# A change to a kernel

A Trainium2 kernel in Tile. Each change is traced through the code before it is run; then its result is given, and at the end why.

## The inputs

From the reference program:

~~~python
D_MODEL = 1024
BATCH = 1
SEQ = 256
DEPTH = 1
RWKV_HEADS = 8
RWKV_HD = 64
RWKV_W = RWKV_HEADS * RWKV_HD
DECAY_LORA = 64
ICLR_LORA = 64
VRES_LORA = 32
GATE_LORA = 128
LNX_EPS = 64e-5
SB_HEADS = 8
SB_HD = 64
SB_W = SB_HEADS * SB_HD
SB_BLOCK = 128
MEM_LEN = 256
MEM_HEADS = 4
MEM_HD = 128
MEM_W = MEM_HEADS * MEM_HD
N_BRANCH = 3
BRANCH_W = 512
D_FF = 2816
CONV_W = 3
NORM_EPS = 1e-6
RWKV_SPLITS = (RWKV_W, RWKV_W, RWKV_W, DECAY_LORA, ICLR_LORA, GATE_LORA)
RWKV_COLS = sum(RWKV_SPLITS)
IN_COLS = RWKV_COLS + 3 * SB_W + MEM_W + N_BRANCH * D_MODEL
DEPTH_2 = 2
N_A = DEPTH_2 // 2
N_B = DEPTH_2 - N_A
M_HEADS = 4
M_DQK = 128
M_DV = D_MODEL // M_HEADS
M_CHUNK = 64
M_SPLITS = [M_HEADS * M_DQK, 2 * M_HEADS * M_DQK, 2 * M_HEADS * M_DQK + M_HEADS * M_DV,
            2 * M_HEADS * M_DQK + 2 * M_HEADS * M_DV, 2 * M_HEADS * M_DQK + 2 * M_HEADS * M_DV + M_HEADS]
M_IN = 2 * M_HEADS * M_DQK + 2 * M_HEADS * M_DV + 2 * M_HEADS
A_HEADS = 8
MOBA_TOPK = 3
def setup_inputs(seed=0):
    out = dict(first_inputs(seed))
    for name, value in second_inputs(seed + 1).items():
        if name != "x":
            out[name + "_2"] = value
    return out
def setup_inputs(seed=0):
    import zlib
    import numpy as np
    out = dict(_drawn_inputs(seed))
    spreads = {}
    factors = {'decay_w2': 6.812,
     'iclr_a0': 4.123,
     'k_k': 4.18,
     'k_a': 2.86,
     'lnx_g': 3.355,
     'lnx_b': 8.0,
     'sb_q_norm_g': 6.12,
     'sb_k_norm_g': 5.764,
     'mem_norm_g': 8.0,
     'mem_q_norm_g': 8.0,
     'mem_k_norm_g': 8.0,
     'conv_b': 3.658,
     'a_h_norm_2': 5.182,
     'kv_norm_2': 8.0,
     'k_norm_2': 8.0,
     'b_norm_2': 8.0,
     'b_q_norm_2': 8.0,
     'f_conv_b_2': 6.134}
    for name, (base, spread) in spreads.items():
        noise = np.random.default_rng([zlib.crc32(name.encode()), seed]).standard_normal(out[name].shape)
        drawn = base * np.exp(spread * noise) if base else spread * noise
        out[name] = __import__('jax').numpy.asarray(drawn.astype(out[name].dtype))
    for name, factor in factors.items():
        out[name] = (out[name] * factor).astype(out[name].dtype)
    return out
~~~

## The kernel

This version passes the check below. Parts that the changes do not touch are left out, as marked.

~~~python
import math
from contextlib import ExitStack
import numpy as np
import concourse.bass as bass
import concourse.tile as tile
from concourse import mybir
F32 = mybir.dt.float32
F32R = mybir.dt.float32r
I32 = mybir.dt.int32
AF = mybir.ActivationFunctionType
OP = mybir.AluOpType
AX = mybir.AxisListType
PSUM = bass.MemoryType.PSUM
T = 256
D = 1024
KD = D // 128
# ... lines 17 to 33 left out
def _up(w, gate_first):
    t = _fp(w).reshape(2, NJ, KD, 128, 128)
    if not gate_first:
        t = t[::-1]
    t = t.transpose(1, 0, 2, 3, 4).reshape(-1, KD, 128, 128)
    return np.concatenate([p.reshape(-1, 128, 128) for p in (t[:HEAD, :6], t[:HEAD, 6:], t[HEAD:])], axis=0)
RWKV_ORDER = [12, 13, 4, 5, 6, 7] + [b + p for p in range(4) for b in (0, 8)]
def weight_tiles(i):
    w_in = i["w_in"][0]
    rw = _fp(w_in[:, :1792]).reshape(14, KD, 128, 128)[RWKV_ORDER].reshape(-1, 128, 128)
    kv = i["w_mem_kv"][0].reshape(KD, 128, 8, 128).transpose(0, 2, 1, 3).reshape(-1, 128, 128)
    out = [kv, rw, _tp(w_in[:, 3328:3840]), _tp(w_in[:, 1792:3328])]
    for n in (2, 1, 0):
        g = _fp(w_in[:, 3840 + n * D:3840 + (n + 1) * D]).reshape(KD, KD, 128, 128)
        b = _fp(i["w_branch"][0, n]).reshape(KD, 4, 128, 128)
        out.append(g[0])
        for m in range(KD):
            out += ([g[m + 1]] if m + 1 < KD else []) + [b[m]]
# ... lines 52 to 68 left out
def vec_list(i):
# ... lines 70 to 80 left out
    return [
        ("norm1_g", _cols(i["norm1_g"])), ("mem_norm_g", _cols(i["mem_norm_g"])),
# ... lines 83 to 99 left out
def const_list():
# ... lines 101 to 108 left out
    out.append(("sbmask", np.where(strict, BIG, -BIG)))
    a = np.arange(64)
    st = (a[:, None] < a[None]).astype(np.float64)
    inc = (a[:, None] <= a[None]).astype(np.float64)
    ev = np.concatenate([st, inc], axis=1)
    od = np.concatenate([inc, st], axis=1)
    out.append(("scmask", np.concatenate([np.tile(ev, (2, 1)), np.tile(od, (2, 1))], axis=1)))
# ... lines 116 to 134 left out
def pack(inputs):
# ... lines 136 to 142 left out
    xT = np.ascontiguousarray(i["x"][0].T.reshape(KD, 128, T).transpose(1, 0, 2))
    memT = np.ascontiguousarray(i["mem"][0].T.reshape(KD, 128, T).transpose(1, 0, 2))
    small = np.concatenate([np.concatenate([i["decay_w2"][0], i["iclr_a2"][0]], axis=0), i["gate_g2"][0]], axis=1)
# ... lines 146 to 149 left out
    cst = np.ascontiguousarray(np.concatenate([v for _, v in early], axis=1))
    cst2 = np.ascontiguousarray(np.concatenate([v for _, v in late], axis=1))
    return dict(xT=xT, memT=memT, small=np.ascontiguousarray(small), vecs=vecs, conv=conv, cst=cst, cst2=cst2, wst=wst)
class Ctx:
    pass
def body(tc, a, out, voff, coff, tap=None, upto=99):
    nc = tc.nc
    es = ExitStack()
    V, A, G, PE = nc.vector, nc.scalar, nc.gpsimd, nc.tensor
    cpool = es.enter_context(tc.tile_pool(name="cpool", bufs=1))
    wpool = es.enter_context(tc.tile_pool(name="wpool", bufs=1))
    xpool = es.enter_context(tc.tile_pool(name="xpool", bufs=1))
    spool = es.enter_context(tc.tile_pool(name="spool", bufs=2))
    dpool = es.enter_context(tc.tile_pool(name="dpool", bufs=1, space=bass.MemoryType.DRAM))
# ... lines 164 to 171 left out
        if tap is not None and name in tap:
            nc.sync.dma_start(tap[name], ap)
    first = {}
    class Stream:
# ... lines 176 to 184 left out
                src = wpool.tile([128, 1024], F32, name="wstg", bufs=3)
                nc.sync.dma_start(src, a["wst"][h])
            hi = wpool.tile([128, 1024], F32R, name="whi", bufs=3)
# ... lines 188 to 195 left out
        def fill(self, h):
            while self.nxt <= h:
                self.load(self.nxt)
                self.nxt += 1
        def take(self, n=1):
            h, o = divmod(self.pos, 8)
            self.fill(h + self.ahead)
# ... lines 203 to 208 left out
    W = Stream()
    class Flow:
        n = 0
        chains = []
        def start(self, gen, gap=0):
            c = [self.n + gap, gen]
            self.chains.append(c)
            return c
# ... lines 217 to 225 left out
                    for c in list(self.chains):
                        if c[0] <= self.n:
                            self.step(c)
        def join(self, c):
            while c in self.chains:
                self.step(c)
    flow = Flow()
    warm = cpool.tile([128, 1], F32, name="warm")
    V.memset(warm, 0.0)
    A.activation(warm, warm, AF.Tanh)
    mix = ExitStack()
    mp = mix.enter_context(tc.tile_pool(name="mix1", bufs=1))
    x0 = mp.tile([128, 8, T], F32, name="x0", tag="uv")
    mst = mp.tile([128, 2048], F32, name="mst", tag="rw_bkt")
    mt = mst.rearrange("p (k t) -> p k t", t=T)
    for h in range(3):
        fw = wpool.tile([128, 1024], F32, name="wstg", bufs=3)
        first[h] = fw
    vecs = cpool.tile(list(a["vecs"].shape), F32, name="vecs")
    cst = cpool.tile(list(a["cst"].shape), F32, name="cst")
    small = cpool.tile([128, 1024], F32, name="small")
    for q in range(4):
        o = slice(q % 2 * 512, q % 2 * 512 + 512)
        nc.sync.dma_start(first[q // 2][:, o], a["wst"][q // 2][:, o])
        nc.sync.dma_start(mt[:, 2 * q:2 * q + 2], a["memT"][:, 2 * q:2 * q + 2])
# ... lines 251 to 263 stand in the diff
    def con(n):
        o, w = coff[n]
        return cst[:, o:o + w]
    ident = con("ident")
    ones = cpool.tile([128, 1], F32, name="ones")
    V.memset(ones, 1.0)
    wz = mp.tile([128, 512], mybir.dt.bfloat16, name="wz", tag="t2", bufs=2)
    G.memset(wz, 0.0)
    def split(h, l, src, scale=None):
        if scale is None:
            A.activation(h, src, AF.Copy)
            V.tensor_tensor(l, src, h.bitcast(F32), op=OP.subtract)
        else:
            A.activation(h, src, AF.Identity, scale=scale, bias=0.0)
            V.scalar_tensor_tensor(l, src, scale, h.bitcast(F32), op0=OP.mult, op1=OP.subtract)
    def x8(name, slot):
        return xpool.tile([128, 2048], F32R, name=name, tag="x8" + slot, bufs=1)
    class Pair:
        def __init__(self, name, slots, mk=x8):
            self.h = mk(name + "h", slots[0])
            self.l = mk(name + "l", slots[1])
            self.H = self.h.rearrange("p (k t) -> p k t", t=T)
            self.L = self.l.rearrange("p (k t) -> p k t", t=T)
    class Half:
        def __init__(self, name, slot):
            t = x8(name, slot)
            v = t.rearrange("p (s k t) -> p s k t", s=2, t=T)
            self.H, self.L = v[:, 0], v[:, 1]
    def mm3(o, X, k, w, start, stop, **kw):
        hi, lo = w
        xh, xl = X.H[:, k], X.L[:, k]
        PE.matmul(o, hi, xh, start=start, stop=False, **kw)
        PE.matmul(o, hi, xl, start=False, stop=False, **kw)
        PE.matmul(o, lo, xh, start=False, stop=stop, **kw)
    def fp_tile(o, X, kn=KD):
        for k in range(kn):
            mm3(o, X, k, W.take(), k == 0, k == kn - 1)
            flow.tick()
    def fp_pairs(X, n, evac, kn=KD, first=0):
        for i in range(first, n, 2):
            ps = ps_acc()
            m = min(2, n - i)
            for j in range(m):
                fp_tile(ps[:, j * T:(j + 1) * T], X, kn)
            evac(i, m, ps.rearrange("p (j t) -> p j t", t=T))
    def tp_groups(X, *groups):
        for k in range(KD):
            for po in groups:
                hi, lo = W.take(4)
                for tt in range(2):
                    s = slice(tt * 128, (tt + 1) * 128)
                    PE.matmul(po[tt], X.H[:, k, s], hi, start=(k == 0), stop=False)
                    PE.matmul(po[tt], X.L[:, k, s], hi, start=False, stop=False)
                    PE.matmul(po[tt], X.H[:, k, s], lo, start=False, stop=(k == KD - 1))
                flow.tick(4)
    def tp_group(X):
        po = [ps_acc(), ps_acc()]
        tp_groups(X, po)
        return po
    def rsqrt(v, n, name, E=V, out=None):
        c = "r" if name[:2] == "rw" else "x"
        w = spool.tile([128, 4 * n], F32, name=name + "w", tag=f"nw{n}{c}")
        y, t, z, p = [w[:, i * n:(i + 1) * n] for i in range(4)]
        c1 = 0.703952253 * 0.375
        E.tensor_scalar(y.bitcast(I32), v.bitcast(I32), -0.5, float(0x5F1FFFF9), op0=OP.mult, op1=OP.add)
        E.tensor_tensor(t, y, y, op=OP.mult)
        E.tensor_tensor(t, t, v, op=OP.mult)
        E.tensor_scalar(t, t, -c1, c1 * 2.38924456, op0=OP.mult, op1=OP.add)
        E.tensor_tensor(z, t, y, op=OP.mult)
        E.tensor_tensor(t, z, z, op=OP.mult)
        y = out if out is not None else y
        if E is G:
            E.tensor_tensor(t, t, v, op=OP.mult)
            E.tensor_scalar(t, t, 64.0 / 9, -5.0 / 3, op0=OP.mult, op1=OP.add)
            E.tensor_tensor(p, t, t, op=OP.mult)
            E.tensor_scalar(p, p, 20.0 / 9, None, op0=OP.add)
            E.tensor_tensor(y, p, z, op=OP.mult)
        else:
            E.scalar_tensor_tensor(t, t, 64.0 / 9, v, op0=OP.mult, op1=OP.mult)
            E.scalar_tensor_tensor(p, t, -10.0 / 3, t, op0=OP.add, op1=OP.mult)
            E.scalar_tensor_tensor(y, p, 5.0, z, op0=OP.add, op1=OP.mult)
        return y
    class Stats:
        def __init__(self, name, E=V):
            self.name, self.E = name, E
            self.acc = None
            self.n = 0
        def add(self, x2):
            sq = spool.tile([128, 2, T], F32, name="st_sq", tag="st_sq", bufs=2)
            A.activation(sq, x2, AF.Square)
            if self.acc is None:
                self.acc = sq
            elif self.n == 1:
                n = spool.tile([128, 2, T], F32, name="st_acc", tag="st_acc", bufs=1)
                self.E.tensor_tensor(n, self.acc, sq, op=OP.add)
                self.acc = n
            else:
                (self.E if self.n < 3 else V).tensor_tensor(self.acc, self.acc, sq, op=OP.add)
            self.n += 1
        def __getattr__(self, n):
            if n in ("rs", "ev"):
                self._rows()
            elif n in ("bc", "bc2"):
                self._spread()
            else:
                raise AttributeError(n)
            return self.__dict__[n]
        def _rows(self):
            nm = self.name
            p = ps_m("st_ps")
            V.tensor_tensor(self.acc[:, 0], self.acc[:, 0], self.acc[:, 1], op=OP.add)
            for tt in range(2):
# ... lines 376 to 382 stand in the diff
            pb = ps_m("st_pb")
            for tt in range(2):
                PE.transpose(pb[:, tt * 128:(tt + 1) * 128], self.rs[:, tt:tt + 1].to_broadcast([128, 128]), ident)
# ... lines 386 to 392 stand in the diff
            sq = mp.tile([128, 512], F32, name="hsq", tag="t2", bufs=2)
            A.activation(sq, po[tt], AF.Square)
            V.tensor_reduce(ss[:, tt * nh:(tt + 1) * nh], sq.rearrange("p (h d) -> p h d", d=w), axis=AX.X, op=OP.add)
        v = spool.tile([128, 2 * nh], F32, name=name + "hv", tag=f"hv{nh}")
# ... lines 397 to 403 stand in the diff
        V.tensor_tensor(qn.rearrange("p (h d) -> p h d", d=w), po[tt].rearrange("p (h d) -> p h d", d=w),
                        rs[:, tt * nh:(tt + 1) * nh].unsqueeze(2).to_broadcast([128, nh, w]), op=OP.mult)
        return qn
    psum_tr = None
    def tok_to_feat(qn, dst, tt, gain):
        p = (psum_tr or ps_m)("tr")
        for j in range(4):
            PE.transpose(p[:, j * 128:(j + 1) * 128], qn[:, j * 128:(j + 1) * 128], ident)
        A.activation(dst[:, :, tt * 128:(tt + 1) * 128], p.rearrange("p (j t) -> p j t", t=128), AF.Identity,
                     scale=gain, bias=0.0)
    s4tag = dict(mkT="s4a", mv="s4b", mqT="s4c", sqT="s4d", skT="s4e", sv="s4b", macc0="s4c", macc1="s4a")
    def s4(name):
# ... lines 416 to 422 stand in the diff
        for tt in range(2):
            tok_to_feat(qn[tt], dst, tt, gain)
    def v_tok(po, st, dst):
        for tt in range(2):
# ... lines 427 to 441 stand in the diff
    for _ in range(10):
        PE.matmul(pw, wz[:, 0:128], wz, start=True, stop=True)
    W.fill(0)
    sm = Stats("sm")
    XM = Pair("xm", "ab")
    for k in range(KD):
        split(XM.H[:, k], XM.L[:, k], mt[:, k], vec("mem_norm_g", k))
        if k % 2:
# ... lines 450 to 464 stand in the diff
    pre = cpool.tile([128, 28], F32, name="pre")
    V.tensor_scalar(pre[:, 0:4], vec("k_k", 0, 4), -1.0, None, op0=OP.mult)
    V.tensor_scalar(pre[:, 4:8], vec("k_a", 0, 4), 0.5, None, op0=OP.mult)
    V.tensor_scalar(pre[:, 8:12], vec("k_a", 0, 4), -0.5, 1.0, op0=OP.mult, op1=OP.add)
    V.tensor_scalar(pre[:, 12:26], vec("mu", 0, 14), -1.0, 1.0, op0=OP.mult, op1=OP.add)
    V.memset(pre[:, 26:27], 0.5)
    V.memset(pre[:, 27:28], C_LD)
    gains = cpool.tile([128, 4], F32, name="gains")
    V.tensor_scalar(gains[:, 0:1], vec("sb_q"), 64 ** -0.5, None, op0=OP.mult)
    V.tensor_scalar(gains[:, 1:2], vec("mem_q"), 128 ** -0.5, None, op0=OP.mult)
    V.tensor_scalar(gains[:, 2:3], vec("qn_tail"), 128 ** -0.5, None, op0=OP.mult)
    lr = mp.tile([128, 2, T], F32, name="lr", tag="s4e")
    G.memset(lr[64:128, 0], 0.0)
    G.memset(lr[0:64, 1], 0.0)
    sgl = mp.tile([128, T], F32, name="sgl")
    def shift(ps2, tiles, dsts):
        n = len(tiles)
        m = mp.tile([128, 2, T + 1], F32, name="rw_m", tag="r2", bufs=4)
        G.memset(m[:, :, 0:1], 0.0)
        for j in range(n):
            A.activation(m[:, j, 1:], ps2[:, j], AF.Identity, scale=vec("mu", tiles[j]), bias=0.0)
            o = 12 + tiles[j]
            V.scalar_tensor_tensor(dsts[j], ps2[:, j], pre[:, o:o + 1], m[:, j, 0:T], op0=OP.mult, op1=OP.add)
    krv = {}
# ... lines 489 to 492 left out
    def rw_evac(i, m, ps2):
# ... lines 494 to 503 left out
        for t_ in tl:
            hf, j = t_ % 4 // 2, t_ // 4 * 2 + t_ % 2
            krv[t_] = krt[hf][:, j]
            ds.append(krv[t_])
        shift(ps2, tl, ds)
    def rw_norms():
        pst = ps_r("rw_pst")
        for p in range(4):
            sx = mp.tile([128, T], F32, name="rw_sq", tag="r2", bufs=4)
            A.activation(sx, krv[4 + p], AF.Square, scale=vec("k_k", p))
            for tt in range(2):
                PE.matmul(pst[:, 4 * p + 2 * tt:4 * p + 2 * tt + 2], sx[:, tt * 128:(tt + 1) * 128], con("bones2"),
                          start=True, stop=True)
        v = spool.tile([128, 16], F32, name="rw_v", bufs=1)
        V.tensor_scalar(v, pst[:, 0:16], 1e-24, None, op0=OP.max)
        return rsqrt(v, 16, "rwk")
    def rw_prep(p, rs, SC, BK, UV, wc):
# ... lines 521 to 524 left out
        at, cum, kk, sx, kp, ld = [f[:, i * T:(i + 1) * T] for i in range(6)]
        wt = f[:, 5 * T:].rearrange("p (c t) -> p c t", t=65)
        pu = ps_r("rw_pu")
        PE.matmul(pu, small[:, cs], lr.rearrange("p a t -> p (a t)"), start=True, stop=True)
        pb = ps_r("rw_pb")
        rx = mp.tile([128, 4, 64], F32, name="rw_rx", tag="r2", bufs=4)
        A.activation(rx, rs[:, 4 * p:4 * p + 4].unsqueeze(2).to_broadcast([128, 4, 64]), AF.Copy)
# ... lines 532 to 535 left out
        A.activation(ld, ld, AF.Identity, scale=C_LD, bias=pre[:, 27:28])
        A.activation(at, pu[:, T:2 * T], AF.Tanh, scale=0.5, bias=half_w0[:, 4 + p:5 + p])
        V.tensor_tensor_scan(cum, con("reset"), ld, 0.0, op0=OP.mult, op1=OP.add)
        G.memset(wt[:, :, 0:1], 1.0)
        A.activation(wt[:, :, 1:], cum.rearrange("p (c t) -> p c t", t=64), AF.Exp)
        iw = cum
        A.activation(iw, cum, AF.Exp, scale=-1.0)
        G.tensor_copy(wc[:, p], wt[:, :, 64])
        V.scalar_tensor_tensor(kk, pk, pre[:, p:p + 1], pb[:, 0:T], op0=OP.mult, op1=OP.mult)
        A.activation(sx, at, AF.Identity, scale=pre[:, 4 + p:5 + p], bias=pre[:, 8 + p:9 + p])
        V.tensor_tensor(kp, sx, pk, op=OP.mult)
        V.scalar_tensor_tensor(sx, pr, vec("r_k", p), kp, op0=OP.mult, op1=OP.mult)
        V.scalar_tensor_tensor(at, at, 1.0, kk, op0=OP.add, op1=OP.mult)
        def ch(x_, par):
            return x_[par * 64:(par + 1) * 64].rearrange("p (c t) -> p c t", t=64)
        for par in range(2):
# ... lines 552 to 557 left out
        yield 16
        PE.matmul(pb[:, T:2 * T], con("bones"), sx, start=True, stop=True)
# ... lines 560 to 564 left out
            PE.transpose(pv4[:, c], kf[:, w - 64:w + 64], ident)
        PE.transpose(pv4[0:64, 0], pv[:, 192:256], ident)
        A.activation(UV[64:128, p, :, 0, :], pv4[64:128, :, 0:64], AF.Copy)
        A.activation(UV[0:64, p, 0:3, 1, :], pv4[0:64, 1:4, 64:128], AF.Copy)
        A.activation(UV[0:64, p, 3, 1, :], pv4[0:64, 0, 64:128], AF.Copy)
        V.tensor_tensor(krt[hf][:, 4 + q], pb[:, T:2 * T], pv, op=OP.mult)
    def rw_scores(p, SC, BK, BA, RB, BKT):
        scm = con("scmask").rearrange("p (a t) -> p a t", t=128)
        both = [f("rw_ps").rearrange("p (c t) -> p c t", t=128) for f in (ps_r, ps_m)]
        for c in range(4):
            for par in range(2):
                s = slice(par * 64, (par + 1) * 64)
                PE.matmul(both[par][:, c], BK[s, p, c], SC[s, p, c, par], start=True, stop=True)
        for par in range(2):
            s = slice(par * 64, (par + 1) * 64)
            o = slice((1 - par) * 64, (2 - par) * 64)
            ps3 = both[par]
            V.tensor_tensor(BA[s, p], ps3[s, :, s], scm[s, par, None, s].to_broadcast([64, 4, 64]), op=OP.mult)
            V.tensor_tensor(RB[s, p], ps3[s, :, o], scm[s, par, None, o].to_broadcast([64, 4, 64]), op=OP.mult)
            V.tensor_tensor(SC[o, p, :, par], ps3[o], scm[o, par, None].to_broadcast([64, 4, 128]), op=OP.mult)
        ps = ps_r("rw_pt")
        for c in range(4):
            PE.transpose(ps[:, c * 128:(c + 1) * 128], BK[:, p, c], ident)
        A.activation(BKT[:, p], ps.rearrange("p (c t) -> p c t", t=128), AF.Copy)
    def run_rwkv():
# ... lines 590 to 597 stand in the diff
        wc = mp.tile([128, 4, 4], F32, name="rw_wc")
        G.memset(UV, 0.0)
        while em.i < 6:
            yield 1
        yield 12
        rs = rw_norms()
# ... lines 604 to 610 stand in the diff
        X = [krt[h][:, 0:2].rearrange("p a (c t) -> p (a c) t", t=64) for h in range(2)]
        Z = mp.tile([128, 16, 64], F32, name="rw_z")
        for h in range(2):
            G.memset(X[h], 0.0)
        G.memset(Z, 0.0)
        nb = mp.tile([128, 16, 16], F32, name="rw_nb", tag="r2", bufs=4)
        xb = mp.tile([128, 16, 16], F32, name="rw_xb", tag="r2", bufs=4)
        tb = mp.tile([128, 15, 15], F32, name="rw_tb", tag="r2", bufs=4)
        xc = mp.tile([128, 16, 16], F32, name="rw_xc", tag="r2", bufs=4)
        G.memset(xb, 0.0)
        G.memset(xb.rearrange("p i j -> p (i j)")[:, 0:256:17], 1.0)
        BAu = BA.rearrange("p q c t -> p (q c) t")
        dn = dpool.tile([8, 16, 16, 16], F32, name="dn")
        dz = dpool.tile([2, 8, 16, 16, 16], F32, name="dz")
        blk = [(slice(64 * (b // 4) + 16 * (b % 4), 64 * (b // 4) + 16 * (b % 4) + 16),
                slice(16 * (b % 4), 16 * (b % 4) + 16)) for b in range(8)]
        for b, (r, j) in enumerate(blk):
            nc.sync.dma_start(dn[b].rearrange("u i j -> i u j"), BAu[r, :, j])
        nc.sync.dma_start(nb, dn.rearrange("b u i j -> (b u) i j"))
        for t in range(1, 16):
            tv = tb[:, 0:t, 0:t]
            V.tensor_tensor(tv, xb[:, 0:t, 0:t].rearrange("p s j -> p j s"),
# ... lines 633 to 646 stand in the diff
            ps = ps_r(name).rearrange("p (u t) -> p u t", t=64)
            for u in range(8):
                for par in range(2):
                    s = slice(par * 64, (par + 1) * 64)
                    PE.matmul(ps[s, u], l[s, u], r[s, u], start=True, stop=True)
            return ps
        for b in (16, 32):
            mk = con(f"lvl{b}")[:, None, :].to_broadcast([128, 8, 64])
            tms = []
            for h in range(2):
                tm = mp.tile([128, 8, 64], F32, name="rw_tm", tag="r2", bufs=4)
                V.tensor_tensor(tm, mm("rw_lt", Bu[h], X[h]), mk, op=OP.mult)
                tms.append(tm)
            for h in range(2):
                yield 4
                pz = mm("rw_lz", tms[h], Zu[h])
                if b != 32:
                    px = mm("rw_lx", Zu[h], tms[h])
                    V.tensor_tensor(X[h], X[h], px, op=OP.add)
                V.tensor_tensor(Zu[h], Zu[h], pz, op=OP.add)
            yield 4
        Y = krt[0][:, 0:4].rearrange("p c (q v) -> p c q v", v=64)
        Sw = None
        for c in range(4):
            pp = ps_r("rw_pp")
# ... lines 672 to 679 left out
            yield 8
# ... lines 681 to 688 left out
            yield 8
            if c < 3:
# ... lines 691 to 707 left out
                if c < 2:
                    Sw = mp.tile([128, 4, 64], F32, name="rw_sw", bufs=1)
                    wb = wc[:, :, c + 1:c + 2].to_broadcast([128, 4, 64])
                    for par in range(2):
                        s = slice(par * 64, (par + 1) * 64)
                        G.tensor_tensor(Sw[s], UV[s, :, c + 1, par], wb[s], op=OP.mult)
            for q in range(4):
                for par in range(2):
                    s = slice(par * 64, (par + 1) * 64)
                    o = slice((1 - par) * 64, (2 - par) * 64)
                    PE.matmul(pp4[o, q, par], RB[s, q, c], UV[s, q, c, par], start=False, stop=True,
                              skip_group_check=True)
            A.activation(Y[64:128, c], pp4[64:128, :, 0], AF.Copy)
            V.tensor_copy(Y[0:64, c], pp4[0:64, :, 1])
            yield 8
        Yf = Y.rearrange("p c q v -> p (c q) v")
        mean = spool.tile([128, 16], F32, name="rw_mean", bufs=1)
        V.tensor_reduce(mean, Yf, axis=AX.X, op=OP.add)
        V.tensor_scalar(mean, mean, 1.0 / 64, None, op0=OP.mult)
        V.tensor_tensor(Yf, Yf, mean.unsqueeze(2).to_broadcast([128, 16, 64]), op=OP.subtract)
        sqy = krt[1][:, 0:4].rearrange("p a (q v) -> p (a q) v", v=64)
        A.activation(sqy, Yf, AF.Square)
        var = spool.tile([128, 16], F32, name="rw_var", bufs=1)
        V.tensor_reduce(var, sqy, axis=AX.X, op=OP.add)
        V.tensor_scalar(var, var, 1.0 / 64, LNX_EPS, op0=OP.mult, op1=OP.add)
# ... lines 733 to 739 stand in the diff
            pyv = py.rearrange("p (q t) -> p q t", t=T)
            for q in range(2):
                for c in range(4):
                    for par in range(2):
                        s = slice(par * 64, (par + 1) * 64)
                        o = slice((1 - par) * 64, (2 - par) * 64)
                        PE.matmul(pyv[s, q, c * 64:(c + 1) * 64], Y[:, c, 2 * hf + q], ident[:, o], start=True,
                                  stop=True)
            pg = ps_r("rw_pg")
            for q in range(2):
                p = 2 * hf + q
                PE.matmul(pg[:, q * T:(q + 1) * T], small[:, 512 + p * 128:512 + (p + 1) * 128], sgl, start=True,
                          stop=True)
            yo = yo_[:, 2 * hf:2 * hf + 2]
            for q in range(2):
                p = 2 * hf + q
                A.activation(yo[:, q], pyv[:, q], AF.Identity, scale=vec("lnx_g", p), bias=vec("lnx_b", p))
            V.tensor_tensor(yo, yo, krt[hf][:, 4:6], op=OP.add)
            V.tensor_tensor(yo, yo, pg.rearrange("p (q t) -> p q t", t=T), op=OP.mult)
            dbg(f"ya{hf}", yo)
            split(YA.H[:, 2 * hf:2 * hf + 2], YA.L[:, 2 * hf:2 * hf + 2], yo)
            yield 6
    class Emit:
        i = 0
    em = Emit()
    def rw_proj(n):
        for _ in range(0, n, 2):
            ps = ps_acc()
            for j in range(2):
                fp_tile(ps[:, j * T:(j + 1) * T], X1)
# ... lines 770 to 772 left out
    ca = flow.start(run_rwkv())
    rw_proj(14)
    def me_scores(h):
        ps = ps_m("me_s")
        ps2 = ps.rearrange("p (a m) -> p a m", m=T)
        mx = spool.tile([128, 2], F32, name="me_mx")
        sm_ = spool.tile([128, 2], F32, name="me_sm")
        pr_ = mp.tile([128, 2, T], F32, name="me_p", tag="t2", bufs=2)
        for tt in range(2):
            PE.matmul(ps2[:, tt], feat["mqT"][:, h, tt * 128:(tt + 1) * 128], feat["mkT"][:, h], start=True, stop=True)
        V.tensor_reduce(mx, ps2, axis=AX.X, op=OP.max, negate=True)
        for tt in range(2):
            A.activation(pr_[:, tt], ps2[:, tt], AF.Exp, bias=mx[:, tt:tt + 1], accum_out=sm_[:, tt:tt + 1])
        V.reciprocal(sm_, sm_)
        V.tensor_tensor(pr_, pr_, sm_.unsqueeze(2).to_broadcast([128, 2, T]), op=OP.mult)
        return pr_
    def memory(po):
        yield from qk_feat(po, None, 4, gains[:, 1:2], "mqT")
        YM = done["yM"] = Half("yM", "a")
        yield 4
        nxt = me_scores(0)
        for h in range(4):
            yield 8
            pr_ = nxt
            pt = ps_m("me_t")
            pt2 = pt.rearrange("p (m t) -> p m t", t=T)
            for mt_ in range(2):
                for tt in range(2):
                    PE.transpose(pt2[:, mt_, tt * 128:(tt + 1) * 128], pr_[:, tt, mt_ * 128:(mt_ + 1) * 128], ident)
            pT = mp.tile([128, 2, T], F32, name="me_pT", bufs=1)
            A.activation(pT, pt2, AF.Copy)
            if h < 3:
                nxt = me_scores(h + 1)
            yield 4
            po_ = ps_m("me_o")
            for mt_ in range(2):
                PE.matmul(po_[:, :T], mv[:, mt_, h * 128:(h + 1) * 128], pT[:, mt_], start=(mt_ == 0), stop=(mt_ == 1))
            split(YM.H[:, h], YM.L[:, h], po_[:, :T])
            dbg(f"ym{h}", YM.H[:, h].bitcast(F32))
        yield 4
    def sticks():
        YB = done["yB"] = Half("yB", "e")
        ehl = mp.tile([128, 4, 384], F32R, name="sb_e", tag="f1")
# ... lines 816 to 824 stand in the diff
                    s = slice(par * 64, (par + 1) * 64)
# ... lines 826 to 859 stand in the diff
    csk = flow.start(qk_feat(pk, None, 8, vec("sb_k"), "skT"))
    sv = s4("sv").rearrange("p a t -> p (a t)").rearrange("p (a c) -> p a c", c=512)
    v_tok(tp_group(X1), None, sv)
    flow.join(csk)
    cb = flow.start(sticks())
    mh = [s4("macc0"), s4("macc1")]
    macc = [mh[m // 4][:, m % 4] for m in range(KD)]
    XO = Pair("xo", "ae")
    for n, chain, Yn in ((2, cm, "yM"), (1, cb, "yB"), (0, ca, "yA")):
        def gate(m):
            pg = ps_acc()
            fp_tile(pg[:, 0:T], X1)
            g = mp.tile([128, T], F32, name="gt", bufs=2)
            A.activation(g, pg[:, 0:T], AF.Tanh, scale=0.5)
            return pg, g
        nxt = gate(0)
        for m in range(KD):
            pg, g = nxt
            if m + 1 < KD:
                nxt = gate(m + 1)
            flow.join(chain)
            fp_tile(pg[:, T:2 * T], done[Yn], 4)
            if n == 2:
                V.scalar_tensor_tensor(macc[m], g, 1.0, pg[:, T:2 * T], op0=OP.add, op1=OP.mult)
# ... lines 884 to 886 left out
            if n == 0:
                split(XO.H[:, m], XO.L[:, m], macc[m], 0.5)
    def residual(X, gains_next, snext, Xn, kn=KD, two=False):
# ... lines 890 to 893 left out
        def after_tile(m):
            for g_, Xo in zip(gains_next, Xn):
                split(Xo.H[:, m], Xo.L[:, m], xt[:, m], vec(g_, m))
            if snext is not None and m % 2:
                snext.add(xt[:, m - 1:m + 1])
        if two:
            ps = [ps_acc() for _ in range(4)]
            for kh in range(2):
                for m in range(KD):
                    o = ps[m // 2][:, m % 2 * T:(m % 2 + 1) * T]
                    for k in range(4 * kh, 4 * kh + 4):
                        mm3(o, X, k, W.take(), k == 0 and m % 2 == 0, k == kn - 1, skip_group_check=True)
                    if kh == 1 and m % 2 == 1:
                        evac(m - 1, 2, ps[m // 2].rearrange("p (j t) -> p j t", t=T))
        elif isinstance(X, list):
            for m in range(KD):
                ps = ps_acc()
                for k in range(kn):
                    hi, lo = W.take()
                    PE.matmul(ps, hi, X[k].rearrange("p s t -> p (s t)"), start=(k == 0), stop=False,
                              skip_group_check=True)
                    PE.matmul(ps[:, 0:T], lo, X[k][:, 0], start=False, stop=(k == kn - 1), skip_group_check=True)
# ... lines 916 to 918 left out
        else:
            for m in range(KD):
                ps = ps_acc()
                fp_tile(ps[:, :T], X, kn)
                evac(m, 1, ps.rearrange("p (j t) -> p j t", t=T))
    xtile = xpool.tile([128, 2048], F32, name="xt", tag="x8c", bufs=1)
    xt = xtile.rearrange("p (k t) -> p k t", t=T)
    for k in range(0, KD, 2):
        nc.gpsimd.dma_start(xt[:, k:k + 2], a["xT"][:, k:k + 2])
    s2 = Stats("s2", G)
# ... lines 929 to 932 left out
    def ffn(X, st, cname, gains_next, snext, Xn_f):
# ... lines 934 to 942 left out
        for b in range(3):
            u = fp.tile([128, 2, T + 2], F32, name=f"ffu{b}")
            G.memset(u[:, :, 0:2], 0.0)
            ub.append(u)
        def evac(i, m, ps2):
            j = i // 2
            u = ub[j % 3]
            V.tensor_tensor(u[:, :, 2:], ps2, st.bc2, op=OP.mult)
# ... lines 951 to 959 left out
            split(Y[j][:, 0], Y[j][:, 1], th)
        ps = [ps_acc() for _ in range(HEAD // 2)]
        for ks in (range(6), range(6, KD)):
            for i in range(HEAD):
                for k in ks:
                    mm3(ps[i // 2][:, i % 2 * T:(i % 2 + 1) * T], X, k, W.take(), k == 0 and i % 2 == 0, k == KD - 1,
                        skip_group_check=True)
                if ks[-1] == KD - 1 and i % 2:
                    evac(i - 1, 2, ps[i // 2].rearrange("p (j t) -> p j t", t=T))
        fp_pairs(X, 2 * NJ, evac, first=HEAD)
# ... lines 970 to 973 left out
    s3 = Stats("s3", G)
# ... lines 975 to 977 left out
    mp = mix.enter_context(tc.tile_pool(name="mix2", bufs=1))
# ... lines 979 to 984 left out
    V.tensor_tensor(gi, pgt[0:4, :T], s3.bc[0:4], op=OP.mult)
    V.tensor_tensor(gf, pgt[32:36, :T], s3.bc[32:36], op=OP.mult)
    V.tensor_scalar(gi, gi, vec("gate_b", 0)[0:4], None, op0=OP.add)
    V.tensor_scalar(gf, gf, vec("gate_b", 1)[0:4], None, op0=OP.add)
    ge = mp.tile([4, T], F32, name="ml_ge")
    A.activation(ge, gf, AF.Abs)
    A.activation(ge, ge, AF.Exp, scale=-1.0)
    A.activation(ge, ge, AF.Ln, bias=1.0)
    V.scalar_tensor_tensor(gf, gf, 0.0, ge, op0=OP.min, op1=OP.subtract)
    gB = mp.tile([4, T], F32, name="ml_gB")
    V.tensor_tensor_scan(gB, ones_row(tc, mp, V), gf, 0.0, op0=OP.mult, op1=OP.add)
# ... lines 996 to 1001 left out
    A.activation(rows[:, 1], rows[:, 1], AF.Exp)
    V.tensor_scalar(rows[:, 2], gM, -1.0, None, op0=OP.mult)
    gcol = mp.tile([128, 3, 2, 4], F32, name="ml_gcol")
    pc = ps_m("ml_pc")
    pcv = pc[:, 0:24].rearrange("p (r a h) -> p r a h", r=3, h=4)
# ... lines 1007 to 1011 left out
    def qk_evac(nm, c_):
        dst = mp.tile([128, 4, T], F32, name=nm)
        qk[nm] = dst
# ... lines 1015 to 1020 left out
    for h in range(4):
# ... lines 1022 to 1028 left out
        A.activation(dm, dm, AF.Exp)
        dms.append(dm)
    for h in range(4):
        pz = ps_m("ml_s")
        PE.matmul(pz[:, 0:256], qk["ml_k"][:, h, 0:128], qk["ml_q"][:, h], start=True, stop=True)
        PE.matmul(pz[:, 256:384], qk["ml_k"][:, h, 128:256], qk["ml_q"][:, h, 128:256], start=True, stop=True)
        V.tensor_tensor(dms[h], dms[h], pz[:, :384], op=OP.mult)
    vx = mp.tile([128, 2, 4, 257], F32, name="ml_v")
    G.memset(vx[:, :, :, 256:257], 1.0)
    so = mp.tile([128, KD, T], F32, name="ml_so")
# ... lines 1039 to 1043 left out
    V.tensor_scalar(hn_half, vec("h_norm", 0, 8), 0.5, None, op0=OP.mult)
    def gated(h):
# ... lines 1046 to 1052 left out
        for k in (2 * h, 2 * h + 1):
            split(XH.H[:, k], XH.L[:, k], so[:, k], hn_half[:, k:k + 1])
# ... lines 1055 to 1058 left out
    for g in range(2):
        po = tp_group(X3)
        for tt in range(2):
            A.activation(vx[:, tt, 2 * g:2 * g + 2, 0:256], po[tt].rearrange("p (h d) -> p h d", d=256), AF.Identity,
                         scale=s3.rs[:, tt:tt + 1], bias=0.0)
# ... lines 1064 to 1077 left out
        den = spool.tile([128, 2, 2], F32, name="ml_den")
        V.scalar_tensor_tensor(den, hd[:, hs], -1.0, hd[:, hs], op0=OP.mult, op1=OP.max)
        V.tensor_tensor(den, den, gcol[:, 1].rearrange("p a h -> p h a")[:, hs], op=OP.max)
        V.tensor_scalar(den, den, 1e15, None, op0=OP.min)
        V.scalar_tensor_tensor(den, den, EPS, den, op0=OP.mult, op1=OP.mult)
        vv = spool.tile([128, 4], F32, name="ml_vv")
        V.scalar_tensor_tensor(vv, hv[:, hs].rearrange("p h a -> p (h a)"), 1.0 / 256, den.rearrange("p h a -> p (h a)"),
                               op0=OP.mult, op1=OP.add)
        rs = rsqrt(vv, 4, "mlr")
        for i in range(4):
            h, tt = 2 * g + i // 2, i % 2
            A.activation(hnum[:, h, tt], hnum[:, h, tt], AF.Identity, scale=rs[:, i:i + 1], bias=0.0)
    fp_pairs(X3, 8, o_evac)
    s4_ = Stats("s4", G)
# ... lines 1092 to 1095 left out
    s5 = Stats("s5", G)
    XQ, XK = ffn(X4, s4_, "conv1", ["b_norm", "kv_norm"], s5, lambda: [Pair("xq", "de"), Pair("xk", "ab")])
    dbg("b2f", xt)
    mix = ExitStack()
    mp = mix.enter_context(tc.tile_pool(name="mix3", bufs=1))
    mbmask = mp.tile([128, 384], F32, name="mbmask")
    nc.sync.dma_start(mbmask, a["cst2"][:, 384:768])
    rope = con("rope").rearrange("p (a c) -> p a c", a=2)
    def rot_feat(X, rotg, tail, name):
        po = tp_group(X)
        rs = head_rs(po, 4, s5.ev, name)
        dst = mp.tile([128, 4, T], F32, name=name, bufs=2)
        for tt in range(2):
            qn = normed(po, tt, rs, 4, name + "n")
# ... lines 1110 to 1124 left out
    def mb_qk(g):
        qk_[g] = (rot_feat(XQ, vec("qn_rot", 0, 32), gains[:, 2:3], "mb_q"),
                  rot_feat(XK, vec("kn_rot", 0, 32), vec("kn_tail"), "mb_k"))
    def mb_scores(g):
        qT, kT = qk_[g]
        for h in range(4):
# ... lines 1131 to 1135 left out
            mx = spool.tile([128, 2], F32, name="mb_mx")
            V.tensor_reduce(mx[:, 0:1], sc[:, 0:128], axis=AX.X, op=OP.max, negate=True)
            V.tensor_reduce(mx[:, 1:2], sc[:, 128:384], axis=AX.X, op=OP.max, negate=True)
            sm_ = spool.tile([128, 2], F32, name="mb_sm")
            A.activation(sc[:, 0:128], sc[:, 0:128], AF.Exp, bias=mx[:, 0:1], accum_out=sm_[:, 0:1])
            A.activation(sc[:, 128:384], sc[:, 128:384], AF.Exp, bias=mx[:, 1:2], accum_out=sm_[:, 1:2])
# ... lines 1142 to 1150 left out
    def mb_values(g):
        po = tp_group(XK)
        vt = mp.tile([128, 2, 512], F32, name="mb_v", bufs=2)
        for tt in range(2):
            A.activation(vt[:, tt], po[tt], AF.Identity, scale=s5.rs[:, tt:tt + 1], bias=0.0)
        for h in range(4):
            pT = pTs[g, h]
            po_ = ps_r("mb_o")
            hs = slice(h * 128, (h + 1) * 128)
            PE.matmul(po_[:, 0:256], vt[:, 0, hs], pT[:, 0:256], start=True, stop=False, skip_group_check=True)
            PE.matmul(po_[:, 128:256], vt[:, 1, hs], pT[:, 256:384], start=False, stop=True, skip_group_check=True)
            split(XA.H[:, 4 * g + h], XA.L[:, 4 * g + h], po_[:, :T])
# ... lines 1163 to 1168 left out
    s6 = Stats("s6", G)
# ... lines 1170 to 1174 left out
    for k in range(KD):
# ... lines 1176 to 1181 left out
def kernel(**inputs):
# ... lines 1183 to 1195 left out
    o = nc.dram_tensor("out_0_dram", (128, KD, T), F32, kind="ExternalOutput").ap()
# ... lines 1197 to 1201 left out
~~~

## The check

Each version is built for the chip and then run in the instruction-level simulator with its race detector on. The run must end, and the outputs must be finite and agree with the reference within bounds. A version can fail by a data race, a semaphore race, a deadlock, NaN or inf, wrong values, a read of memory that it has not written, or a refusal by the build. The simulator fills memory that was never written with NaN and refuses most reads of bytes that still belong to an earlier tile. Tile gives a tile its slot at its first write; tiles of one tag take their slots in the order in which the code first writes them, while other ready work may be reordered; a deadlock over slots is found when the kernel is built. The race detector takes semaphore waits and drains, with what follows from them, as order. Queue order serves between TensorE's matmuls and transposes, except in the row-tile case below; on another engine it does not order a compute instruction's write after an earlier compute instruction's read, whatever the distance. It also counts as data races, when nothing orders them, two engines on one PSUM bank and 32-partition quadrant, reads included; two matmuls from different row tiles of one tiling mode into one bank and quadrant; and two Pool instructions in which different Q7 cores both read or both write the same 16 partitions, the cores being counted from each operand's start partition. A wait on an engine's compute instruction covers its earlier compute instructions. Most reads of SBUF or PSUM bytes last written under another tensor's name are refused, padding included.

## Change 1, to the kernel above

~~~diff
--- before.py
+++ after.py
@@ -251,13 +251,11 @@
         if q == 0:
             nc.scalar.dma_start(vecs, a["vecs"])
     nc.sync.dma_start(first[2], a["wst"][2])
+    W.fill(3)
     nc.sync.dma_start(x0[:, 0:4], a["xT"][:, 0:4])
-    W.fill(3)
+    W.fill(4)
     nc.sync.dma_start(x0[:, 4:8], a["xT"][:, 4:8])
     nc.sync.dma_start(cst[:, 0:128], a["cst"][:, 0:128])
-    W.fill(4)
-    nc.sync.dma_start(cst[:, 128:], a["cst"][:, 128:])
-    nc.sync.dma_start(small, a["small"])
     def vec(n, k=0, w=1):
         o = voff[n][0] + k
         return vecs[:, o:o + w]
@@ -376,7 +374,7 @@
                 PE.matmul(p[:, tt:tt + 1], self.acc[:, 0, tt * 128:(tt + 1) * 128], ones[:, 0:1], start=True, stop=True)
             self.v = spool.tile([128, 2], F32, name=nm + "_v", tag="st_v", bufs=4)
             V.tensor_scalar(self.v, p[:, 0:2], 1.0 / D, EPS, op0=OP.mult, op1=OP.add)
-            self.rs = rsqrt(self.v, 2, nm, G, spool.tile([128, 2], F32, name=nm + "_rs", tag="st_rs", bufs=4))
+            self.rs = rsqrt(self.v, 2, nm, V if nm == "s1" else G, spool.tile([128, 2], F32, name=nm + "_rs", tag="st_rs", bufs=4))
             self.ev = spool.tile([128, 2], F32, name=nm + "_ev", tag="st_ev", bufs=4)
             V.tensor_scalar(self.ev, self.v, EPS, None, op0=OP.mult)
         def _spread(self):
@@ -386,7 +384,7 @@
             self.bc = spool.tile([128, T], F32, name=self.name + "_bc", tag="st_bc", bufs=2)
             A.activation(self.bc, pb[:, :T], AF.Copy)
             self.bc2 = self.bc[:, None, :].to_broadcast([128, 2, T])
-    def head_rs(po, nh, ev, name):
+    def head_rs(po, nh, ev, name, E=V):
         w = 512 // nh
         ss = spool.tile([128, 2 * nh], F32, name=name + "ss", tag=f"hss{nh}")
         for tt in range(2):
@@ -397,7 +395,7 @@
         for tt in range(2):
             s = slice(tt * nh, (tt + 1) * nh)
             V.tensor_scalar(v[:, s], ss[:, s], 1.0 / w, EPS if ev is None else ev[:, tt:tt + 1], op0=OP.mult, op1=OP.add)
-        return rsqrt(v, 2 * nh, name)
+        return rsqrt(v, 2 * nh, name, E)
     def normed(po, tt, rs, nh, name):
         w = 512 // nh
         qn = mp.tile([128, 512], F32, name=name, tag="qn", bufs=2)
@@ -416,7 +414,7 @@
         return mp.tile([128, 4, T], F32, name=name, tag=s4tag[name])
     feat = {}
     def qk_feat(po, st, nh, gain, name):
-        rs = head_rs(po, nh, st and st.ev, name)
+        rs = head_rs(po, nh, st and st.ev, name, G)
         dst = feat[name] = s4(name)
         qn = [normed(po, tt, rs, nh, name + "n") for tt in range(2)]
         yield 24
@@ -427,15 +425,26 @@
             A.activation(dst[:, tt], po[tt], AF.Identity, scale=st.rs[:, tt:tt + 1] if st else 1.0, bias=0.0)
         return dst
     def x1_chain():
-        yield 28
+        yield 16
+        s1.add(x0[:, 0:2])
+        s1.add(x0[:, 2:4])
+        yield 8
+        s1.add(x0[:, 4:6])
+        s1.add(x0[:, 6:8])
+        yield 4
         sm._rows()
+        yield 12
+        s1._rows()
         yield 8
-        s1._rows()
-        yield 12
         s1._spread()
-        for k in range(KD):
-            V.scalar_tensor_tensor(x0[:, k], x0[:, k], vec("norm1_g", k), s1.bc, op0=OP.mult, op1=OP.mult)
-            split(X1.H[:, k], X1.L[:, k], x0[:, k])
+        with tc.high_priority():
+            for k in range(KD):
+                V.scalar_tensor_tensor(x0[:, k], x0[:, k], vec("norm1_g", k), s1.bc, op0=OP.mult, op1=OP.mult)
+                split(X1.H[:, k], X1.L[:, k], x0[:, k])
+        yield 4
+        nc.sync.dma_start(cst[:, 128:], a["cst"][:, 128:])
+        yield 8
+        nc.sync.dma_start(small, a["small"])
     order = ExitStack()
     order.enter_context(tc.manual_schedule(engines={mybir.EngineType.PE}))
     pw = ps_r("warm_ps")
@@ -450,15 +459,12 @@
             sm.add(mt[:, k - 1:k + 1])
     s1 = Stats("s1")
     X1 = Pair("x1", "cd")
-    for k in range(0, KD, 2):
-        s1.add(x0[:, k:k + 2])
-    x1c = flow.start(x1_chain())
+    flow.start(x1_chain())
     pmk, pmv = [ps_r(), ps_r()], [ps_acc(), ps_acc()]
     tp_groups(XM, pmk, pmv)
     mv = s4("mv").rearrange("p a t -> p (a t)").rearrange("p (a c) -> p a c", c=512)
     v_tok(pmv, sm, mv)
     flow.start(qk_feat(pmk, sm, 4, vec("mem_k"), "mkT"))
-    flow.join(x1c)
     half_w0 = cpool.tile([128, 8], F32, name="half_w0")
     V.tensor_scalar(half_w0, vecs[:, voff["w0"][0]:voff["w0"][0] + 8], 0.5, None, op0=OP.mult)
     C_LD = -0.5 * math.exp(-0.5)
@@ -590,8 +596,8 @@
         SC = mp.tile([128, 4, 4, 2, 128], F32, name="rw_sc")
         bk_ = xpool.tile([128, 2048], F32, name="rw_bk", tag="x8e", bufs=1)
         BK = bk_.rearrange("p (q c t) -> p q c t", q=4, c=4)
-        ba_ = mp.tile([128, 1536], F32, name="rw_ba", tag="sbt")
-        BA = ba_[:, 0:1024].rearrange("p (q c t) -> p q c t", q=4, c=4)
+        ba_ = mp.tile([128, 1024], F32, name="rw_ba")
+        BA = ba_.rearrange("p (q c t) -> p q c t", q=4, c=4)
         RB = mp.tile([128, 4, 4, 64], F32, name="rw_rb")
         UV = mp.tile([128, 4, 4, 2, 64], F32, name="rw_uv", tag="uv")
         BKT = mp.tile([128, 4, 4, 128], F32, name="rw_bkt")
@@ -604,7 +610,7 @@
         for p in range(4):
             while em.i < 8 + 2 * p:
                 yield 1
-            yield 4
+            yield 8
             yield from rw_prep(p, rs, SC, BK, UV, wc)
             yield 8
             rw_scores(p, SC, BK, BA, RB, BKT)
@@ -633,14 +639,14 @@
                             nb[:, 0:t, t][:, None, :].to_broadcast([128, t, t]), op=OP.mult)
             V.tensor_reduce(xb[:, t, 0:t], tv, axis=AX.X, op=OP.add)
         V.tensor_copy(xc, xb.rearrange("p i j -> p j i"))
-        for w, sb in ((1, xc), (0, xb)):
+        for w, sb in ((0, xb), (1, xc)):
             nc.sync.dma_start(dz[w].rearrange("b u i j -> (b u) i j"), sb)
+        for h in range(2):
+            for b, (r, j) in enumerate(blk):
+                nc.sync.dma_start(X[h][r, :, j], dz[0, b, 8 * h:8 * h + 8].rearrange("u i j -> i u j"))
         for b, (r, j) in enumerate(blk):
             nc.sync.dma_start(Z[r, :, j], dz[1, b].rearrange("u i j -> i u j"))
-        for b, (r, j) in enumerate(blk):
-            for h in range(2):
-                nc.sync.dma_start(X[h][r, :, j], dz[0, b, 8 * h:8 * h + 8].rearrange("u i j -> i u j"))
-        yield 64
+        yield 72
         Bu = [BAu[:, 8 * h:8 * h + 8] for h in range(2)]
         Zu = [Z[:, 8 * h:8 * h + 8] for h in range(2)]
         def mm(name, l, r):
@@ -733,7 +739,7 @@
         rs = rsqrt(var, 16, "rwg")
         V.tensor_tensor(Yf, Yf, rs.unsqueeze(2).to_broadcast([128, 16, 64]), op=OP.mult)
         YA = done["yA"] = Half("yA", "b")
-        yield 24
+        yield 32
         yo_ = mp.tile([128, 4, T], F32, name="rw_yo", tag="rw_bkt")
         for hf in range(2):
             py = ps_r("rw_py")
@@ -816,9 +822,12 @@
         eh, el = ehl[:, 0:2], ehl[:, 2:4]
         negtri = mp.tile([128, 128], F32R, name="sb_nt")
         A.activation(negtri, con("negtri"), AF.Copy)
-        for p in range(4):
-            ze = mp.tile([128, 4, 384], F32, name="sb_ze", tag="sbt")
-            z, e = ze[:, 0:2], ze[:, 2:4]
+        flow.join(cm)
+        ze = xpool.tile([128, 2048], F32, name="sb_ze", tag="x8b", bufs=1)[:, 0:1536].rearrange("p (a t) -> p a t", a=4)
+        zo = [mp.tile([128, 512], F32, name=f"sb_zo{i}", tag="t2", bufs=2) for i in range(2)]
+        zs = [[ze[:, 0], ze[:, 1]], [t_[:, 0:384] for t_ in zo]]
+        e = ze[:, 2:4]
+        def logits(p):
             pz = [ps_m("sb_z") for _ in range(2)]
             for tt in range(2):
                 for par in range(2):
@@ -826,34 +835,43 @@
                     PE.matmul(pz[par][:, tt * 256:256 + tt * 128], feat["skT"][s, p, tt * 128:(tt + 1) * 128],
                               feat["sqT"][s, p, tt * 128:], start=True, stop=True)
             for par in range(2):
-                V.tensor_tensor(z[:, par], pz[par][:, :384], con("sbmask"), op=OP.min)
-            A.activation(e, z, AF.Abs)
+                z = zs[p % 2][par]
+                V.tensor_tensor(z, pz[par][:, :384], con("sbmask"), op=OP.min)
+                A.activation(e[:, par], z, AF.Abs)
             A.activation(e, e, AF.Exp, scale=-1.0)
             A.activation(e, e, AF.Ln, bias=1.0)
-            V.scalar_tensor_tensor(e, z, 0.0, e, op0=OP.max, op1=OP.add)
+            for par in range(2):
+                V.scalar_tensor_tensor(e[:, par], zs[p % 2][par], 0.0, e[:, par], op0=OP.max, op1=OP.add)
             split(eh, el, e)
-            yield 20
+        logits(0)
+        for p in range(4):
+            yield 16 if p else 20
             for par in range(2):
+                z = zs[p % 2][par]
                 pc = ps_m("sb_c")
                 PE.matmul(pc[:, 0:384], negtri, eh[:, par], start=True, stop=False, skip_group_check=True)
                 PE.matmul(pc[:, 0:384], negtri, el[:, par], start=False, stop=False, skip_group_check=True)
                 for x_ in (eh, el):
                     PE.matmul(pc[:, 128:256], negtri[:, 0:1].to_broadcast([128, 128]), x_[:, par, 256:384], start=False,
                               stop=(x_ is el), skip_group_check=True)
-                V.tensor_tensor(z[:, par], z[:, par], pc[:, :384], op=OP.add)
-            A.activation(z, z, AF.Exp)
-            yield 8
+                V.tensor_tensor(z, z, pc[:, :384], op=OP.add)
+                A.activation(z, z, AF.Exp)
+            yield 4
+            if p < 3:
+                logits(p + 1)
+            yield 4
             po_ = ps_m("sb_o")
             for par in range(2):
                 s = slice(par * 64, (par + 1) * 64)
                 h = 2 * p + par
-                PE.matmul(po_[s, 0:256], sv[:, 0, h * 64:(h + 1) * 64], z[:, par, 0:256], start=True, stop=False,
+                z = zs[p % 2][par]
+                PE.matmul(po_[s, 0:256], sv[:, 0, h * 64:(h + 1) * 64], z[:, 0:256], start=True, stop=False,
                           skip_group_check=True)
-                PE.matmul(po_[s, 128:256], sv[:, 1, h * 64:(h + 1) * 64], z[:, par, 256:384], start=False, stop=True,
+                PE.matmul(po_[s, 128:256], sv[:, 1, h * 64:(h + 1) * 64], z[:, 256:384], start=False, stop=True,
                           skip_group_check=True)
             split(YB.H[:, p], YB.L[:, p], po_[:, :T])
             dbg(f"yb{p}", YB.H[:, p].bitcast(F32))
-            yield 4
+        yield 4
     cm = flow.start(memory(tp_group(X1)))
     flow.start(qk_feat(tp_group(X1), None, 8, gains[:, 0:1], "sqT"))
     pk = tp_group(X1)
~~~

### Trace

1. Hunks in order.
   - Prologue: `W.fill(3)` and `W.fill(4)` move ahead of the `x0` loads; the loads of `cst[:, 128:]` and `small` leave.
   - `_rows`: `rsqrt` goes to Vector for s1.
   - `head_rs` takes `E`; `qk_feat` passes `G`.
   - `x1_chain`: new yields, the s1 adds inside, priority around the X1 splits, then the two removed loads. `flow.join(x1c)` goes.
   - `rw_ba`: own tag, [128,1024].
   - Yields 4→8, 64→72, 24→32; the `dz`, X and Z DMAs are reordered.
   - `sticks`: `ze` in x8b, `zo` in two t2 slots, logits one pair ahead, `flow.join(cm)` first.

2. Prologue. Could a moved fill block `x0`? The fourth and fifth `wstg` tiles (3 buffers) need the conversions of loads 0 and 1, whose sources are `first[0]` and `first[1]`. A later `whi` tile waits for matmuls on XM, which come from `memT`. None of these needs `x0`. The inside of `load` is left out. The waits visible here form no cycle.

3. Late `cst[:, 128:]` and `small`: is a column read before it is written? The chain starts just before `tp_groups(XM, pmk, pmv)`, which ticks 8·2·4 = 64. With a first step at tick 1, the resumptions fall at 17, 25, 29, 41, 49, 53 and 61. With steps only at multiples of 4, they fall at 20, 28, 32, 44, 52, 56 and 64. So `cst` is written by 56 and `small` by 64. Inside that window the PE uses `ident` (columns 0:128, still loaded in the prologue) and `ones`. The first printed readers of the rest are `con("bones2")` in `rw_norms`, after `while em.i < 6`, and `small[:, cs]` in `rw_prep`; both come later, in `rw_proj`.

4. The removed join: who writes X1 before `rw_proj(14)` reads it? The splits are traced at tick 49 or 52, inside the 64, so every X1 half is written before the first `fp_tile(..., X1)`. `x0` shares tag "uv" with UV, and `G.memset(UV, 0.0)` is traced in `run_rwkv`, after the splits. `tc.high_priority()` is not defined in the printed lines; it wraps only Vector and Scalar work, whose data dependencies remain.

5. Stats slots. `st_acc` has one buffer, and `st_sq` two. The second s1 add needs `st_acc`, held by sm until `sm._rows()`. That is traced at 29, after the s1 adds at 17 and 25. Does `sm._rows` wait on s1? It reads sm's accumulator, a PSUM tile and `ones`; its PE work follows the warm-up matmuls on `wz` and matmuls on XM only. It can run, it frees `st_acc`, and the s1 sums follow.

6. `rsqrt`. On `G` the operands are `v`, columns of `w` and, for Stats, the `out` tile, all SBUF; the PSUM reads in `head_rs` stay on Scalar. The Trainium skill says GpSimd cannot access PSUM, and no operand breaks that. Values: (t−5/3)²+20/9 = t²−10t/3+5, the Vector form. All these instructions span 128 partitions from 0, so each Q7 core stays on its own 16.

7. `rw_ba`: 6 KiB of tag "sbt" leave and 4 KiB arrive, so mix1 shrinks. The view covers the whole 1024 columns, as 4·4·64.

8. DMA order. `xb` goes to `dz[0]` and `xc` to `dz[1]`; X reads `dz[0, b, 8h:8h+8]` and Z reads `dz[1, b]`, the same pairing as before. Memsets of X and Z precede in code under the same names, so Tile orders the DMA writes after them.

9. x8b now carries XM.l, then `ze`, then YA. If YA were first written before `ze`, `ze` would wait for the yA branch, which comes after the join on sticks: a cycle. Count from the start of `ca`: `rw_proj` gives 112 ticks and four `tp_group` calls give 32 each, so `cb` starts at 240 and `logits(0)` writes `ze` near 241. On the RWKV side, printed yields give scores for p=0 near 96, then 32 per p, ending near 192; +72 = 264; the two levels add 24 → 288; the four chunks at 24 → 384; +32 → 416 for the first YA split. Left-out yields could only make that later. Sticks runs 20+8, three times 24, and 4, ending near 345. So `ze` is written first and its last reader is traced before YA's first write.

10. t2 (2 slots) is held by `zo` from `logits(1)` to the end of sticks. Does a `me_p` or `hsq` tile come between? `flow.join(cm)` closes `me_p`. In fact `cm` starts at 144 and takes about 81 ticks, to 225, so the join finds it finished. `flow.join(csk)` precedes `cb`, and both `hsq` users run at the first step of their chains. After sticks begins, no printed mix1 line takes t2.

11. Shifted neighbours. `lr` shares s4e with skT: `rw_prep(3)` reads `lr` near 168, and skT is written near 233. `rw_bk` shares x8e with YB: its printed reads end with `rw_scores` near 192, and the first YB split is near 269. The added 16 ticks leave both orders standing.

12. Sticks by hand. p=0: z is `ze[:,0]` and `ze[:,1]`, e is `ze[:,2:4]`; min writes z, Abs writes e, split writes eh and el. The pc matmuls of p=0 read eh and el before `logits(1)` rewrites them. `logits(1)` writes `zo`, so the z of p=0 survives until its `po_` matmuls. p=1: `logits(2)` rewrites `ze[:,0:2]`, after p=0's `po_` reads in code. p=3 uses `zo` again after p=1's `po_`. `if p < 3` stops the last call. Indices match: pz `:384`, z `0:256` and `256:384`. Columns 1536:2048 of the tile are never read.

13. PSUM in sticks: `logits(p+1)` asks for two `ps_m` tiles after both pc tiles; the Vector adds that release pc need no later PE work, and the min releases pz. The two `par` row tiles write separate `pz` tiles, hence separate banks. The PE order therefore has no wait on its own future.

14. Weighing. No fault was found. The riskiest access is `ze` in x8b against YA, closed by `cb = flow.start(sticks())` running some 170 ticks before `YA.H` is split; next is `zo` in t2, closed by `flow.join(cm)`. Residual doubt lies in the left-out `Flow`, `load` and rw lines. The version is expected to pass.

Verdict before the run: it passes the check (chance of passing: 83 in 100).

### Result

The version passed the check. It also gave the right result on a Trainium2 chip.

## Why change 1 passed

A near version deadlocked:

~~~text
DeadlockException: Deadlock detected!
Tile xt_3687 (needed by I-3688, InstDMACopy from kernel.py::945) is waiting for a slot of tag 'x8c' of pool 'xpool' (bufs=1); all of that tag's slots are held by x1h_200.
Tile sb_ze_1915 (needed by I-1924, InstTensorTensor from kernel.py::839) is waiting for a slot of tag 'sbt' of pool 'mix1' (bufs=1); all of that tag's slots are held by rw_ba_521.
Tile wstg_2415 (needed by I-2416, InstDMACopy from kernel.py::186) is waiting for a slot of tag 'wstg' (without tag= or offset=, a tile's tag is its name) of pool 'wpool' (bufs=3); all of that tag's slots are held by wstg_2158, wstg_2264, wstg_2346.
[cut]
~~~

From that version to this one:

~~~diff
--- before.py
+++ after.py
@@ -597,6 +597,6 @@
         bk_ = xpool.tile([128, 2048], F32, name="rw_bk", tag="x8e", bufs=1)
         BK = bk_.rearrange("p (q c t) -> p q c t", q=4, c=4)
-        ba_ = mp.tile([128, 1536], F32, name="rw_ba", tag="sbt")
-        BA = ba_[:, 0:1024].rearrange("p (q c t) -> p q c t", q=4, c=4)
+        ba_ = mp.tile([128, 1024], F32, name="rw_ba")
+        BA = ba_.rearrange("p (q c t) -> p q c t", q=4, c=4)
         RB = mp.tile([128, 4, 4, 64], F32, name="rw_rb")
         UV = mp.tile([128, 4, 4, 2, 64], F32, name="rw_uv", tag="uv")
@@ -824,5 +824,5 @@
         A.activation(negtri, con("negtri"), AF.Copy)
         flow.join(cm)
-        ze = mp.tile([128, 4, 384], F32, name="sb_ze", tag="sbt")
+        ze = xpool.tile([128, 2048], F32, name="sb_ze", tag="x8b", bufs=1)[:, 0:1536].rearrange("p (a t) -> p a t", a=4)
         zo = [mp.tile([128, 512], F32, name=f"sb_zo{i}", tag="t2", bufs=2) for i in range(2)]
         zs = [[ze[:, 0], ze[:, 1]], [t_[:, 0:384] for t_ in zo]]
~~~

The risk is the slot for `ze`, because the PE follows code order (`manual_schedule`) and `ze` must be free before the first `negtri` matmul. Counted from `ca`'s start with printed yields only, `sticks` starts near tick 240. `logits(0)` writes `ze` near 241, and the pc matmuls, which need eh and el computed from it, come near 261.

The near version put `ze` in "sbt" behind `rw_ba`. BA's last printed reader is `mm("rw_lt", Bu[h], X[h])`. With scores ending near 192 and `yield 72`, the two levels read it near 264 and 276, behind the pc matmuls. The message names `sb_ze` waiting on `rw_ba`. That the circle closes through PE order is likely; the `xt` and `wstg` waits look like followers.

In the kernel before, the same tag held: four steps of 28 and `yield 64` put the last BA read near 252, ahead of 261.

Now `tag="x8b"` in `xpool` gives `ze` the slot of XM's low half, whose reads end in `tp_groups(XM, pmk, pmv)`, and `rw_ba` has its own tag. The next x8b tile, YA, is first written near 416, after sticks ends near 345. The deciding rule comes from the message: when all of its tag's slots are held, a tile waits until a holder is released.

The trace in hindsight. The forecast was right. Step 9 decided it: `ze` precedes YA in x8b, recounted as 241 to 345 against 416. Step 7 checked only the space of the retagged `rw_ba` and did not see that `rw_ba` and `ze` no longer sharing "sbt" is what frees `ze` from BA's late readers. Step 1 is loose on the prologue: `W.fill(4)` moves ahead of the second `x0` load only, and the load of `x0[:, 0:4]` still precedes it; nothing later rests on this.

Step 10 is false in "both `hsq` users": four `qk_feat` calls reach it in mix1 (mkT, mqT, sqT, skT). Its conclusion stands, since each does so at its chain's first step and the last starts at 208, before sticks.

Steps 2, 9, 11 and 14 leaned on left-out `load`, `Flow` or rw lines. The pass settles the slot doubts for the build, including x8b and t2, and the separate chip run gave the right result.

To carry over. When added yields delay one chain while PE runs in code order, recount for each shared single-buffer tag whether the holder's last PE read still precedes the first PE instruction that depends on the next tile.
